# A change to a kernel

A Trainium2 kernel in Tile for eight cores. Each change is traced through the code before it is run; then its result is given, and at the end why.

## The inputs

From the reference program:

~~~python
D_MODEL = 1024
BATCH = 1
SEQ = 2048
DEPTH = 1
GDN_HEADS = 8
GDN_HEAD_DIM = 128
GDN_WIDTH = GDN_HEADS * GDN_HEAD_DIM
GDN_CONV = 4
CHUNK = 64
CONV_WIDTH = 1024
SHORT_CONV = 3
MIX_WIDTH = GDN_WIDTH + CONV_WIDTH
EPS = 1e-6
PROJ_SPLITS = (
    3 * GDN_WIDTH,
    GDN_WIDTH,
    GDN_HEADS,
    GDN_HEADS,
    CONV_WIDTH,
    CONV_WIDTH,
    CONV_WIDTH,
    CONV_WIDTH,
)
PROJ_WIDTH = sum(PROJ_SPLITS)
kernel_name = "hybrid_gdn_shortconv_block"
_drawn_inputs = setup_float32
def setup_float32(seed: int = 0) -> dict:
    key = jax.random.key(0)
    ks = jax.random.split(key, 12)
    f32 = jnp.float32
    x = jax.random.normal(ks[0], (BATCH, SEQ, D_MODEL), f32)
    norm_in_w = 1.0 + 0.02 * jax.random.normal(ks[1], (DEPTH, D_MODEL), f32)
    w_in = jax.random.normal(ks[2], (DEPTH, D_MODEL, PROJ_WIDTH), f32) * D_MODEL ** -0.5
    conv_qkv_w = jax.random.normal(ks[3], (DEPTH, GDN_CONV, 3 * GDN_WIDTH), f32) * GDN_CONV ** -0.5
    A_log = jnp.log(jax.random.uniform(ks[4], (DEPTH, GDN_HEADS), f32, minval=1.0, maxval=16.0))
    dt = jnp.exp(jax.random.uniform(ks[5], (DEPTH, GDN_HEADS), f32,
                                    minval=math.log(1e-3), maxval=math.log(1e-1)))
    dt_bias = dt + jnp.log(-jnp.expm1(-dt))
    gdn_norm_w = 1.0 + 0.02 * jax.random.normal(ks[6], (DEPTH, GDN_HEAD_DIM), f32)
    conv_w = jax.random.normal(ks[7], (DEPTH, SHORT_CONV, CONV_WIDTH), f32) * SHORT_CONV ** -0.5
    conv_b = 0.01 * jax.random.normal(ks[8], (DEPTH, CONV_WIDTH), f32)
    w_out = jax.random.normal(ks[9], (DEPTH, MIX_WIDTH, D_MODEL), f32) * MIX_WIDTH ** -0.5
    final_norm_w = 1.0 + 0.02 * jax.random.normal(ks[10], (D_MODEL,), f32)
    return {"x": x, "norm_in_w": norm_in_w, "w_in": w_in, "conv_qkv_w": conv_qkv_w,
            "A_log": A_log, "dt_bias": dt_bias, "gdn_norm_w": gdn_norm_w,
            "conv_w": conv_w, "conv_b": conv_b, "w_out": w_out,
            "final_norm_w": final_norm_w}
def setup_float32(seed=0):
    import zlib
    import numpy as np
    out = dict(_drawn_inputs(seed))
    spreads = {}
    factors = {'norm_in_w': 2.811, 'gdn_norm_w': 7.763, 'conv_b': 8.0, 'final_norm_w': 2.923}
    for name, (base, spread) in spreads.items():
        noise = np.random.default_rng([zlib.crc32(name.encode()), seed]).standard_normal(out[name].shape)
        drawn = base * np.exp(spread * noise) if base else spread * noise
        out[name] = jnp.asarray(drawn.astype(out[name].dtype))
    for name, factor in factors.items():
        out[name] = (out[name] * factor).astype(out[name].dtype)
    return out
def setup_inputs():
    return {k: jnp.asarray(v).astype(jnp.bfloat16) for k, v in setup_float32(0).items()}
~~~

## The kernel

This version passes the check below. Lines that stand in the diff are not repeated here, as marked.

~~~python
from concourse import mybir
import concourse.bass as bass
BF = mybir.dt.bfloat16
F32 = mybir.dt.float32
I32 = mybir.dt.int32
AF = mybir.ActivationFunctionType
OP = mybir.AluOpType
GROUPS = [list(range(8))]
EPS = 1e-6
def input_shard_spec():
    return {}
def bc(ap, axis, n):
    u = ap.unsqueeze(axis)
    shp = list(u.shape)
    shp[axis] = n
    return u.to_broadcast(shp)
def kernel(tc, ins, outs):
    nc = tc.nc
    out = outs[0]
    x = ins["x"][0]
    w_in = ins["w_in"][0].rearrange("(k p) c -> p k c", p=128)
    w_out = ins["w_out"][0].rearrange("(k p) c -> p k c", p=128)
    cq = ins["conv_qkv_w"][0]
    cw = ins["conv_w"][0]
    pid = nc.sync.partition_id()
    from contextlib import ExitStack
    with ExitStack() as es:
        cst = es.enter_context(tc.sbuf_pool(name="cst", bufs=1))
        big = es.enter_context(tc.sbuf_pool(name="big", bufs=4))
        wk = es.enter_context(tc.sbuf_pool(name="wk", bufs=2))
# ... lines 31 to 73 stand in the diff
        nc.vector.tensor_copy(out=ident[:], in_=identf[:])
        uincl = cst.tile([128, 128], F32, name="uincl")
        nc.vector.tensor_tensor(out=uincl[:], in0=ji[:], in1=ii[:], op=OP.is_le)
        lstr = cst.tile([128, 128], F32, name="lstr")
        nc.vector.tensor_tensor(out=lstr[:], in0=ji[:], in1=ii[:], op=OP.is_gt)
        uinb = cst.tile([128, 128], BF, name="uinb")
        nc.vector.tensor_copy(out=uinb[:], in_=uincl[:])
        ustr = cst.tile([128, 128], F32, name="ustr")
        nc.vector.tensor_tensor(out=ustr[:], in0=ji[:], in1=ii[:], op=OP.is_lt)
        xu = cst.tile([128, 128], F32, name="xu")
        nc.vector.tensor_tensor(out=xu[:], in0=xi[:], in1=ustr[:], op=OP.mult)
        onef = cst.tile([128, 128], F32, name="onef")
        nc.vector.memset(onef[:], 1.0)
        oneb = cst.tile([128, 1], BF, name="oneb")
        nc.vector.memset(oneb[:], 1.0)
        nh = cst.tile([128, 8], F32, name="nh")
# ... lines 90 to 95 stand in the diff
            nc.vector.tensor_scalar(out=t[:], in0=xu[:], scalar1=float(2 ** l), scalar2=None, op0=OP.is_ge)
            gl.append(t)
        msk = []
        for l in range(7):
            t = cst.tile([128, 128], BF, name=f"msk{l}")
            nc.vector.tensor_tensor(out=t[:], in0=gl[l][:], in1=gl[l + 1][:], op=OP.subtract)
            msk.append(t)
        E = []
        for l in range(1, 7):
# ... lines 105 to 127 stand in the diff
            nc.vector.reciprocal(out=rstd[:, h:h + 1], in_=rstd[:, h:h + 1])
            xs = wk.tile([128, 1024], BF, tag="yo", name="xs", bufs=1)
            nc.vector.tensor_scalar(out=xs[:], in0=xt[h][:], scalar1=rstd[:, h:h + 1], scalar2=None, op0=OP.mult)
            pt = ps.tile([128, 8, 128], BF, tag="g", name="pt")
            for kb in range(8):
# ... lines 133 to 143 stand in the diff
        pre = cst.tile([128, 2, 8], F32, name="pre")
        gsend = cst.tile([128, 8, 2, 2], F32, name="gsend")
        gall = cst.tile([128, 8, 2, 2], F32, name="gall")
        nc.vector.tensor_tensor(out=pre[:], in0=pg[:, :, 8:16], in1=bc(dtb[:], 1, 2), op=OP.add)
        nc.scalar.activation(out=pre[:], in_=pre[:], func=AF.Softplus)
        th = cst.tile([128, 2, 8], F32, name="th")
        nc.scalar.activation(out=th[:], in_=pg[:, :, 0:8], func=AF.Tanh, scale=0.5)
        nc.scalar.activation(out=negA[:], in_=alg[:], func=AF.Exp)
        nc.vector.tensor_scalar(out=gsend[:, :, :, 0].rearrange("p s h -> p h s"), in0=th[:], scalar1=0.5, scalar2=0.5, op0=OP.mult, op1=OP.add)
        nc.vector.scalar_tensor_tensor(out=gsend[:, :, :, 1].rearrange("p s h -> p h s"), in0=pre[:], scalar=-1.0, in1=bc(negA[:], 1, 2), op0=OP.mult, op1=OP.mult)
        with tc.collective(replica_groups=GROUPS, shared_outs=[gall[:]], sems=1, stream="gate") as cc:
# ... lines 155 to 160 stand in the diff
        nc.vector.tensor_copy(out=gv[:].rearrange("p (h r) -> p h r", h=2), in_=gall[:, :, :, 1].rearrange("p r h -> p h r"))
        pgc = ps.tile([128, 3, 16], F32, tag="g", name="pgc")
        mm(pgc[:, 0, :], uincl[:], gv[:])
        mm(pgc[:, 1, :], lstr[:], gv[:])
# ... lines 165 to 170 stand in the diff
            pd = ps.tile([128, 4, 128], F32, tag="g", name="pd")
            pe = ps.tile([128, 4, 128], F32, tag="lev", bufs=1, name="pe")
            for n in range(4):
                c = sb * 4 + n
                lg = wk.tile([128, 128], F32, name="lg")
# ... lines 176 to 297 stand in the diff
                for m in range(2):
# ... lines 299 to 306 stand in the diff
                pqm = ps.tile([128, 2, 2, 128], F32, tag="g", name="pqm")
                s2 = slice(n2 * 2, n2 * 2 + 2)
                for m in range(2):
                    n = n2 * 2 + m
# ... lines 311 to 429 stand in the diff
~~~

## The check

Each version is built for the chip and then run in the instruction-level simulator with its race detector on. The run must end, and the outputs must be finite and agree with the reference within bounds. A version can fail by a data race, a semaphore race, a deadlock, NaN or inf, wrong values, a read of memory that it has not written, or a refusal by the build. The simulator fills memory that was never written with NaN and refuses most reads of bytes that still belong to an earlier tile. Tile gives a tile its slot at its first write; tiles of one tag take their slots in the order in which the code first writes them, while other ready work may be reordered; a deadlock over slots is found when the kernel is built. The race detector takes semaphore waits and drains, with what follows from them, as order. Queue order serves between TensorE's matmuls and transposes, except in the row-tile case below; on another engine it does not order a compute instruction's write after an earlier compute instruction's read, whatever the distance. It also counts as data races, when nothing orders them, two engines on one PSUM bank and 32-partition quadrant, reads included; two matmuls from different row tiles of one tiling mode into one bank and quadrant; and two Pool instructions in which different Q7 cores both read or both write the same 16 partitions, the cores being counted from each operand's start partition. A wait on an engine's compute instruction covers its earlier compute instructions. Most reads of SBUF or PSUM bytes last written under another tensor's name are refused, padding included.

## Change 1, to the kernel above

~~~diff
--- before.py
+++ after.py
@@ -31,43 +31,37 @@
         ps = es.enter_context(tc.psum_pool(name="ps", bufs=2))
         def mm(o, l, r, start=True, stop=True, **kw):
             return nc.tensor.matmul(o, lhsT=l, rhs=r, start=start, stop=stop, **kw)
-        xt = [cst.tile([128, 1024], BF, name=f"xt{h}") for h in range(2)]
+        xt = [cst.tile([128, 1024], BF, name="xt0"), wk.tile([128, 1024], BF, tag="yt", name="xt1", bufs=1)]
         nc.sync.dma_start(out=xt[0][:], in_=x[bass.ds(pid * 128, 128), :])
         prm = cst.tile([32, 128], BF, name="prm")
         nc.vector.memset(prm[:], 0.0)
-        nc.sync.dma_start(out=prm[0:8, :], in_=ins["norm_in_w"][0].rearrange("(k p) -> k p", p=128))
+        prn = cst.tile([32, 128], BF, name="prn")
+        nc.vector.memset(prn[:], 0.0)
+        nc.scalar.dma_start(out=prn[0:8, :], in_=ins["norm_in_w"][0].rearrange("(k p) -> k p", p=128))
+        nc.scalar.dma_start(out=prn[8:9, :], in_=ins["gdn_norm_w"][:, :])
         wab = cst.tile([128, 8, 16], BF, name="wab")
-        nc.sync.dma_start(out=wab[:], in_=w_in[:, :, 4096:4112])
+        nc.scalar.dma_start(out=wab[:], in_=w_in[:, :, 4096:4112])
         dtb = cst.tile([128, 8], BF, name="dtb")
-        nc.sync.dma_start(out=dtb[:], in_=ins["dt_bias"][:, :].to_broadcast([128, 8]))
+        nc.scalar.dma_start(out=dtb[:], in_=ins["dt_bias"][:, :].to_broadcast([128, 8]))
         alg = cst.tile([128, 8], BF, name="alg")
-        nc.sync.dma_start(out=alg[:], in_=ins["A_log"][:, :].to_broadcast([128, 8]))
+        nc.scalar.dma_start(out=alg[:], in_=ins["A_log"][:, :].to_broadcast([128, 8]))
+        nc.sync.dma_start(out=xt[1][:], in_=x[bass.ds(pid * 128 + 1024, 128), :])
+        nc.sync.dma_start(out=prm[8:20, :], in_=cq[:, :].rearrange("j (b c) -> j b c", b=3)[:, :, bass.ds(pid * 128, 128)])
+        nc.sync.dma_start(out=prm[20:23, :], in_=cw[:, bass.ds(pid * 128, 128)])
+        nc.sync.dma_start(out=prm[23:24, :], in_=ins["conv_b"][:, bass.ds(pid * 128, 128)])
         COLS = [0, 1024, 2048, 3072, 6160, 5136, 4112, 7184]
         W = [cst.tile([128, 8, 128], BF, name=f"w{i}") for i in range(8)]
         def loadw(i):
-            nc.sync.dma_start(out=W[i][:], in_=w_in[:, :, bass.ds(pid * 128 + COLS[i], 128)])
+            return nc.sync.dma_start(out=W[i][:], in_=w_in[:, :, bass.ds(pid * 128 + COLS[i], 128)])
+        loadw(1)
         loadw(0)
-        loadw(1)
-        loadw(2)
-        nc.sync.dma_start(out=prm[8:20, :], in_=cq[:, :].rearrange("j (b c) -> j b c", b=3)[:, :, bass.ds(pid * 128, 128)])
-        nc.sync.dma_start(out=prm[20:23, :], in_=cw[:, bass.ds(pid * 128, 128)])
-        nc.sync.dma_start(out=prm[23:24, :], in_=ins["conv_b"][:, bass.ds(pid * 128, 128)])
-        nc.sync.dma_start(out=prm[24:25, :], in_=ins["gdn_norm_w"][:, :])
-        loadw(3)
-        nc.sync.dma_start(out=xt[1][:], in_=x[bass.ds(pid * 128 + 1024, 128), :])
-        for i in range(4, 8):
-            loadw(i)
-        fnw = cst.tile([128, 1024], BF, name="fnw")
-        nc.sync.dma_start(out=fnw[:], in_=ins["final_norm_w"][:].unsqueeze(0).to_broadcast([128, 1024]))
-        wo = cst.tile([128, 16, 1024], BF, name="wo")
-        for i in range(4):
-            nc.sync.dma_start(out=wo[:, 4 * i:4 * i + 4, :], in_=w_out[:, 4 * i:4 * i + 4, :])
         ji = cst.tile([128, 128], I32, name="ji")
         ii = cst.tile([128, 128], I32, name="ii")
         nc.gpsimd.iota(ji[:], [[0, 128]], base=0, channel_multiplier=1)
         nc.gpsimd.iota(ii[:], [[1, 128]], base=0, channel_multiplier=0)
         xi = cst.tile([128, 128], I32, name="xi")
         nc.vector.tensor_tensor(out=xi[:], in0=ji[:], in1=ii[:], op=OP.bitwise_xor)
+        pairi = cst.tile([128, 128], I32, name="pairi")
         identf = cst.tile([128, 128], F32, name="identf")
         nc.vector.tensor_tensor(out=identf[:], in0=ji[:], in1=ii[:], op=OP.is_equal)
         ident = cst.tile([128, 128], BF, name="ident")
@@ -90,6 +84,9 @@
         nc.vector.memset(nh[:], -0.5)
         epst = cst.tile([128, 1], F32, name="epst")
         nc.vector.memset(epst[:], EPS)
+        pair = cst.tile([128, 128], F32, name="pair")
+        nc.vector.tensor_single_scalar(out=pairi[:], in_=xi[:], scalar=63, op=OP.bitwise_and)
+        nc.vector.tensor_scalar(out=pair[:], in0=pairi[:], scalar1=0.0, scalar2=None, op0=OP.is_equal)
         gl = []
         for l in range(8):
             t = cst.tile([128, 128], BF, name=f"gge{l}")
@@ -105,23 +102,33 @@
             t = cst.tile([128, 4, 128], BF, name=f"E{l}")
             nc.gpsimd.tensor_copy(out=t[:], in_=bc(ident[:], 1, 4))
             E.append(t)
+        pn = ps.tile([128, 32], BF, tag="g", name="pn")
+        nc.tensor.transpose(pn[:], prn[:], ident[0:32, 0:32])
+        nw = cst.tile([128, 16], F32, name="nw")
+        nc.vector.tensor_copy(out=nw[:], in_=pn[:, 0:16])
+        gnw = nw[:, 8:9]
         pp = ps.tile([128, 32], BF, tag="g", name="pp")
         nc.tensor.transpose(pp[:], prm[:], ident[0:32, 0:32])
         par_t = cst.tile([128, 32], F32, name="par_t")
         nc.vector.tensor_copy(out=par_t[:], in_=pp[:])
-        nw = par_t[:, 0:8]
         def cqw(b, j):
             return par_t[:, 8 + j * 3 + b:9 + j * 3 + b]
         def cww(j):
             return par_t[:, 20 + j:21 + j]
         cbb = par_t[:, 23:24]
-        gnw = par_t[:, 24:25]
         ss = cst.tile([128, 2], F32, name="ss")
         rstd = cst.tile([128, 2], F32, name="rstd")
         mine = [cst.tile([128, 8, 128], BF, name=f"mine{h}") for h in range(2)]
         ev = [[big.tile([128, 8, 4, 128], BF, tag="big", name=f"ev{h}{g}") for g in range(2)] for h in range(2)]
         junk = cst.tile([128, 1024], BF, name="junk")
         pg = ps.tile([128, 2, 16], F32, tag="o", bufs=1, name="pg")
+        mine_inst = [[None, None], [None, None]]
+        def gather(h, g):
+            sl = slice(4 * g, 4 * g + 4)
+            with tc.collective(replica_groups=GROUPS, shared_outs=[ev[h][g][:]], sems=1, stream=f"ag{h}{g}") as cc:
+                (recv,) = cc.sems
+                inc = cc.remote_dma_broadcast_einops(ev[h][g][:].rearrange("p r k t -> p r (k t)"), mine[h][:, sl, :].rearrange("p k t -> p (k t)"), remote_sem=recv, repeat="R p f -> S p R f")
+                cc.wait_inc(recv, inc, acquire=[ev[h][g][:]])
         for h in range(2):
             nc.scalar.activation(out=junk[:], in_=xt[h][:], func=AF.Square, accum_out=ss[:, h:h + 1])
             nc.scalar.activation(out=rstd[:, h:h + 1], in_=ss[:, h:h + 1], func=AF.Sqrt, scale=1.0 / 1024, bias=epst[:])
@@ -133,11 +140,9 @@
                 nc.tensor.transpose(pt[:, kb, :], xs[:, kb * 128:(kb + 1) * 128], ident[:])
             for g in range(2):
                 sl = slice(4 * g, 4 * g + 4)
-                nc.vector.tensor_tensor(out=mine[h][:, sl, :], in0=pt[:, sl, :], in1=bc(nw[:, sl], 2, 128), op=OP.mult)
-                with tc.collective(replica_groups=GROUPS, shared_outs=[ev[h][g][:]], sems=1, stream=f"ag{h}{g}") as cc:
-                    (recv,) = cc.sems
-                    inc = cc.remote_dma_broadcast_einops(ev[h][g][:].rearrange("p r k t -> p r (k t)"), mine[h][:, sl, :].rearrange("p k t -> p (k t)"), remote_sem=recv, repeat="R p f -> S p R f")
-                    cc.wait_inc(recv, inc, acquire=[ev[h][g][:]])
+                mine_inst[h][g] = nc.vector.tensor_tensor(out=mine[h][:, sl, :], in0=pt[:, sl, :], in1=bc(nw[:, sl], 2, 128), op=OP.mult)
+                if h == 0:
+                    gather(h, g)
             for kb in range(8):
                 mm(pg[:, h, :], mine[h][:, kb, :], wab[:, kb, :], start=(kb == 0), stop=(kb == 7))
         negA = cst.tile([128, 8], F32, name="negA")
@@ -155,6 +160,27 @@
             (recv,) = cc.sems
             inc = cc.remote_dma_broadcast_einops(gall[:].rearrange("p r h k -> p r (h k)"), gsend[:].rearrange("p r h k -> p r (h k)"), remote_sem=recv, rearrange="R P S F -> S P R F")
             cc.wait_inc(recv, inc, acquire=[gall[:]])
+        gather(1, 0)
+        gather(1, 1)
+        def after(inst, dep):
+            tc.add_manual_dep(inst.ins, dep.ins.name, mybir.DependencyInfo(mybir.DependencyClass.Sync, mybir.DependencyReason.DATA), reason="order")
+        after(loadw(2), mine_inst[0][1])
+        loadw(3)
+        after(loadw(4), mine_inst[1][1])
+        for i in range(5, 8):
+            loadw(i)
+        fnw = cst.tile([128, 1024], BF, name="fnw")
+        nc.sync.dma_start(out=fnw[:], in_=ins["final_norm_w"][:].unsqueeze(0).to_broadcast([128, 1024]))
+        fnw2 = cst.tile([128, 512], BF, name="fnw2")
+        xr = [cst.tile([128, 512], BF, name=f"xr{q}") for q in range(2)]
+        for hf in range(2):
+            pr, sl = slice(hf * 64, hf * 64 + 64), slice(hf * 512, hf * 512 + 512)
+            nc.sync.dma_start(out=fnw2[pr, :], in_=ins["final_norm_w"][sl].unsqueeze(0).to_broadcast([64, 512]))
+            for q in range(2):
+                nc.sync.dma_start(out=xr[q][pr, :], in_=x[bass.ds(pid * 64 + 1024 + q * 512, 64), sl])
+        wo = cst.tile([128, 16, 1024], BF, name="wo")
+        for i in range(4):
+            nc.sync.dma_start(out=wo[:, 4 * i:4 * i + 4, :], in_=w_out[:, 4 * i:4 * i + 4, :])
         beta = cst.tile([128, 16], F32, name="beta")
         gv = cst.tile([128, 16], F32, name="gv")
         nc.vector.tensor_copy(out=beta[:].rearrange("p (h r) -> p h r", h=2), in_=gall[:, :, :, 0].rearrange("p r h -> p h r"))
@@ -165,6 +191,7 @@
         mm(pgc[:, 2, :], onef[:], gv[:])
         eg3 = cst.tile([128, 3, 16], F32, name="eg3")
         nc.scalar.activation(out=eg3[:], in_=pgc[:], func=AF.Exp)
+        last_exp = [None]
         DT = cst.tile([128, 16, 128], BF, name="DT")
         EGB = cst.tile([128, 16, 128], BF, name="EGB")
         for sb in range(4):
@@ -176,122 +203,160 @@
                 nc.vector.tensor_scalar(out=lg[:], in0=lstr[:], scalar1=gv[:, c:c + 1], scalar2=None, op0=OP.mult)
                 mm(pd[:, n, :], lg[:], uincl[:])
                 mm(pe[:, n, :], gv[:, c:c + 1].to_broadcast([128, 128]), uincl[:])
-            dtmp = wk.tile([128, 4, 128], BF, name="dtmp")
+            dtmp = wk.tile([128, 4, 128], BF, tag="sq", name="dtmp")
             nc.scalar.activation(out=dtmp[:], in_=pd[:], func=AF.Exp)
-            nc.scalar.activation(out=EGB[:, sb * 4:sb * 4 + 4, :], in_=pe[:], func=AF.Exp)
+            last_exp[0] = nc.scalar.activation(out=EGB[:, sb * 4:sb * 4 + 4, :], in_=pe[:], func=AF.Exp)
             nc.vector.tensor_tensor(out=DT[:, sb * 4:sb * 4 + 4, :], in0=dtmp[:], in1=bc(uinb[:], 1, 4), op=OP.mult)
         Sf = cst.tile([128, 128], F32, name="Sf")
-        mixo = [cst.tile([128, 8, 128], BF, name=f"mixo{h}") for h in range(2)]
-        mixc = [cst.tile([128, 8, 128], BF, name=f"mixc{h}") for h in range(2)]
-        allo = [cst.tile([128, 8, 128], BF, name=f"allo{h}") for h in range(2)]
-        allc = [cst.tile([128, 8, 128], BF, name=f"allc{h}") for h in range(2)]
-        def proj(blk, sb, bufs=2):
+        NT = [128, 64, 64]
+        mixo = [cst.tile([128, 8, NT[q]], BF, name=f"mixo{q}") for q in range(3)]
+        mixc = [cst.tile([128, 8, NT[q]], BF, name=f"mixc{q}") for q in range(3)]
+        allo = [cst.tile([128, 8, NT[q]], BF, name=f"allo{q}") for q in range(3)]
+        allc = [cst.tile([128, 8, NT[q]], BF, name=f"allc{q}") for q in range(3)]
+        def mixslice(m, sb):
+            if sb < 2:
+                t = m[0][:, sb * 4:sb * 4 + 4, :]
+            else:
+                t = m[sb - 1][:]
+            return t.rearrange("p s t -> p (s t)")
+        def proj(blk, sb, res):
             h, r0 = sb // 2, (sb % 2) * 4
             p = ps.tile([128, 512], F32, tag="proj", name="pj")
+            res.append(p)
             for kb in range(8):
                 mm(p[:], W[blk][:, kb, :], ev[h][kb // 4][:, r0:r0 + 4, kb % 4, :], start=(kb == 0), stop=(kb == 7))
-            return p
+                if kb % 2 == 1:
+                    yield
         prevP = [None, None, None]
+        prevC = [None]
         Sb_prev = [None]
-        def gdn(sb):
-            h = sb // 2
-            E_ = E
-            cs = slice(sb * 4, sb * 4 + 4)
-            kq = wk.tile([128, 4, 2, 128], BF, name="kq")
-            kT = wk.tile([128, 4, 128], BF, name="kT")
-            vT = wk.tile([128, 4, 128], BF, name="vT", bufs=1)
+        st = [dict() for _ in range(4)]
+        def genA(sb):
+            d = st[sb]
+            kq = d["kq"] = wk.tile([128, 4, 2, 128], BF, name="kq")
+            kT = d["kT"] = wk.tile([128, 4, 128], BF, name="kT")
+            vT = d["vT"] = wk.tile([128, 4, 128], BF, name="vT", bufs=1)
             dst = [kq[:, :, 1, :], kT[:], vT[:]]
             for b in (1, 0, 2):
-                p = proj(b, sb)
+                r = []
+                yield from proj(b, sb, r)
                 P = wk.tile([128, 515], BF, name=f"P{b}")
                 if sb == 0:
                     nc.gpsimd.memset(P[:, 0:3], 0.0)
                 else:
                     nc.gpsimd.tensor_copy(out=P[:, 0:3], in_=prevP[b][:, 512:515])
                 prevP[b] = P
-                nc.scalar.activation(out=P[:, 3:515], in_=p[:], func=AF.Copy)
+                nc.scalar.activation(out=P[:, 3:515], in_=r[0][:], func=AF.Copy)
                 t = [wk.tile([128, 512], BF, name=f"t{j}") for j in range(4)]
                 for j in range(4):
                     nc.vector.tensor_scalar(out=t[j][:], in0=P[:, j:j + 512], scalar1=cqw(b, j), scalar2=None, op0=OP.mult)
+                    if j % 2 == 1:
+                        yield
                 nc.vector.tensor_tensor(out=t[0][:], in0=t[0][:], in1=t[1][:], op=OP.add)
                 nc.vector.tensor_tensor(out=t[2][:], in0=t[2][:], in1=t[3][:], op=OP.add)
+                yield
                 nc.vector.tensor_tensor(out=t[0][:], in0=t[0][:], in1=t[2][:], op=OP.add)
-                nc.scalar.activation(out=dst[b], in_=t[0][:].rearrange("p (n t) -> p n t", n=4), func=AF.Silu)
+                act = nc.scalar.activation(out=dst[b], in_=t[0][:].rearrange("p (n t) -> p n t", n=4), func=AF.Silu)
+                if sb == 0 and b == 1:
+                    tc.add_manual_dep(act.ins, last_exp[0].ins.name, mybir.DependencyInfo(mybir.DependencyClass.NoSync, mybir.DependencyReason.DATA), reason="table")
+                yield
+        def genZ(sb):
+            r = []
+            yield from proj(3, sb, r)
+            sz = st[sb]["sz"] = wk.tile([128, 512], BF, name="sz")
+            nc.scalar.activation(out=sz[:], in_=r[0][:], func=AF.Silu)
+            yield
+        def par(t, l, odd):
+            b = 2 ** l
+            return t.rearrange("p n (m e b) -> p n m e b", e=2, b=b)[:, :, :, odd, :]
+        def genB(sb):
+            d = st[sb]
+            kq, kT, vT = d["kq"], d["kT"], d["vT"]
+            cs = slice(sb * 4, sb * 4 + 4)
             qT = kq[:, :, 1, :]
             k2 = wk.tile([128, 4, 128], BF, tag="sq", name="k2")
             q2 = wk.tile([128, 4, 128], BF, tag="sq", name="q2")
             nc.scalar.activation(out=k2[:], in_=kT[:], func=AF.Square)
-            nc.scalar.activation(out=q2[:], in_=qT, func=AF.Square)
+            nc.gpsimd.tensor_tensor(out=q2[:], in0=qT, in1=qT, op=OP.mult)
+            qd = wk.tile([128, 4, 128], BF, name="qd")
+            nc.gpsimd.tensor_tensor(out=qd[:], in0=qT, in1=EGB[:, cs, :], op=OP.mult)
+            ptk = ps.tile([128, 2, 4, 128], BF, tag="g", name="ptk")
+            for n in range(4):
+                nc.tensor.transpose(ptk[:, 0, n, :], kT[:, n, :], ident[:])
+            yield
             pss = ps.tile([128, 8], F32, tag="g", name="pss")
             for n in range(4):
                 mm(pss[:, n:n + 1], k2[:, n, :], oneb[:])
-                mm(pss[:, 4 + n:5 + n], q2[:, n, :], oneb[:])
-            sk = wk.tile([128, 8], F32, name="sk")
-            nc.vector.tensor_scalar(out=sk[:], in0=pss[:], scalar1=EPS, scalar2=None, op0=OP.add)
+            sk = wk.tile([128, 4], F32, name="sk")
+            nc.vector.tensor_scalar(out=sk[:], in0=pss[:, 0:4], scalar1=EPS, scalar2=None, op0=OP.add)
             rk = wk.tile([128, 4], F32, name="rk")
-            nc.gpsimd.tensor_tensor(out=rk[:], in0=sk[:, 0:4], in1=nh[:, 0:4], op=OP.pow)
-            cv = wk.tile([128, 4], F32, name="cv")
+            nc.gpsimd.tensor_tensor(out=rk[:], in0=sk[:], in1=nh[:, 0:4], op=OP.pow)
+            vk = wk.tile([128, 4, 2, 128], BF, name="vk")
+            UAK = wk.tile([128, 4, 3, 128], BF, name="UAK")
+            for n in range(4):
+                nc.scalar.activation(out=UAK[:, n, 2, :], in_=ptk[:, 0, n, :], func=AF.Copy, scale=eg3[:, 1, sb * 4 + n:sb * 4 + n + 1])
+                if n % 2 == 1:
+                    yield
+            rc = wk.tile([128, 4], F32, name="rc")
+            nc.vector.reciprocal(out=rc[:], in_=sk[:])
             cn = wk.tile([128, 4], F32, name="cn")
             cnb = wk.tile([128, 4], BF, name="cnb")
             ce = wk.tile([128, 4], F32, name="ce")
+            cv = wk.tile([128, 4], F32, name="cv")
+            nc.vector.scalar_tensor_tensor(out=cnb[:], in0=rc[:], scalar=-1.0, in1=beta[:, cs], op0=OP.mult, op1=OP.mult)
+            pcb = ps.tile([128, 4, 128], F32, tag="g", name="pcb")
+            for n in range(4):
+                mm(pcb[:, n, :], cnb[:, n:n + 1].to_broadcast([128, 128]), ident[:])
+            nc.vector.scalar_tensor_tensor(out=cn[:], in0=rc[:], scalar=-1.0, in1=beta[:, cs], op0=OP.mult, op1=OP.mult)
+            nc.vector.tensor_tensor(out=ce[:], in0=cn[:], in1=eg3[:, 0, cs], op=OP.mult)
+            yield
+            nc.vector.tensor_tensor(out=kq[:, :, 0, :], in0=pcb[:], in1=kT[:], op=OP.mult)
             nc.vector.tensor_tensor(out=cv[:], in0=rk[:], in1=beta[:, cs], op=OP.mult)
-            nc.vector.scalar_tensor_tensor(out=cn[:], in0=rk[:], scalar=-1.0, in1=cv[:], op0=OP.mult, op1=OP.mult)
-            nc.vector.tensor_copy(out=cnb[:], in_=cn[:])
-            nc.vector.tensor_tensor(out=ce[:], in0=cn[:], in1=eg3[:, 0, cs], op=OP.mult)
-            ptk = ps.tile([128, 2, 4, 128], BF, tag="g", name="ptk")
-            for n in range(4):
-                nc.tensor.transpose(ptk[:, 0, n, :], kT[:, n, :], ident[:])
-            for n in range(4):
-                nc.tensor.transpose(ptk[:, 1, n, :], vT[:, n, :], ident[:])
-            vk = wk.tile([128, 4, 2, 128], BF, name="vk")
-            UAK = wk.tile([128, 4, 3, 128], BF, name="UAK")
-            nc.vector.tensor_tensor(out=UAK[:, :, 2, :], in0=ptk[:, 0], in1=bc(eg3[:, 1, cs], 2, 128), op=OP.mult)
-            nc.vector.tensor_tensor(out=vk[:, :, 1, :], in0=ptk[:, 0], in1=bc(ce[:], 2, 128), op=OP.mult)
-            nc.vector.tensor_tensor(out=vk[:, :, 0, :], in0=ptk[:, 1], in1=bc(cv[:], 2, 128), op=OP.mult)
-            pcb = ps.tile([128, 4, 128], F32, tag="g", name="pcb")
-            for n in range(4):
-                mm(pcb[:, n, :], cnb[:, n:n + 1].to_broadcast([128, 128]), ident[:])
-            nc.vector.tensor_tensor(out=kq[:, :, 0, :], in0=pcb[:], in1=kT[:], op=OP.mult)
+            yield
             for n2 in range(2):
                 pkk = ps.tile([128, 2, 2, 128], F32, tag="g", name="pkk")
                 for m in range(2):
                     n = n2 * 2 + m
                     mm(pkk[:, m], kT[:, n, :], kq[:, n])
                 nc.vector.tensor_tensor(out=UAK[:, n2 * 2:n2 * 2 + 2, 0:2, :], in0=pkk[:], in1=bc(DT[:, sb * 4 + n2 * 2:sb * 4 + n2 * 2 + 2, :], 2, 2), op=OP.mult)
-            Um = []
-            for l in range(7):
-                u = wk.tile([128, 4, 128], BF, name=f"Um{l}", bufs=1)
-                nc.gpsimd.tensor_tensor(out=u[:], in0=UAK[:, :, 0, :], in1=bc(msk[l][:], 1, 4), op=OP.mult)
-                Um.append(u)
+                yield
+            Um = [wk.tile([128, 4, 128], BF, name=f"Um{l}", bufs=1) for l in range(7)]
             R = wk.tile([128, 4, 128], BF, name="R")
             T = wk.tile([128, 4, 128], BF, name="T")
+            nc.vector.tensor_tensor(out=Um[0][:], in0=UAK[:, :, 0, :], in1=bc(msk[0][:], 1, 4), op=OP.mult)
             nc.vector.tensor_tensor(out=R[:], in0=Um[0][:], in1=bc(ident[:], 1, 4), op=OP.add)
+            for l in range(1, 7):
+                nc.gpsimd.tensor_tensor(out=Um[l][:], in0=UAK[:, :, 0, :], in1=bc(msk[l][:], 1, 4), op=OP.mult)
+            yield
             nc.vector.transpose(out=T[:].rearrange("p a b -> p (a b)"), in_=R[:].rearrange("p a b -> p (a b)"))
-            def par(t, l, odd):
-                b = 2 ** l
-                nb = 128 // (2 * b)
-                return t.rearrange("p n (m e b) -> p n m e b", e=2, b=b)[:, :, :, odd, :]
+            for n in range(4):
+                nc.tensor.transpose(ptk[:, 1, n, :], vT[:, n, :], ident[:])
+            yield
+            for n in range(4):
+                nc.scalar.activation(out=vk[:, n, 1, :], in_=ptk[:, 0, n, :], func=AF.Copy, scale=ce[:, n:n + 1])
+                nc.scalar.activation(out=vk[:, n, 0, :], in_=ptk[:, 1, n, :], func=AF.Copy, scale=cv[:, n:n + 1])
+                if n % 2 == 1:
+                    yield
             for l in range(1, 7):
                 b = 2 ** l
                 nb = 64 // b
-                Et = E_[l - 1]
+                Et = E[l - 1]
                 pe_ = ps.tile([128, 4, nb, b], F32, tag="lev", bufs=1, name="pe_")
                 for n in range(4):
                     mm(pe_[:, n], Um[l][:, n, :], par(T[:], l, 0)[:, n])
-                idb = ident[:].rearrange("p (m e b) -> p m e b", e=2, b=b)[:, :, 0, :]
-                if nb == 1:
-                    nc.vector.tensor_tensor(out=Et[:, :, 0:64], in0=pe_[:, :, 0, :], in1=bc(ident[:, 0:64], 1, 4), op=OP.add)
-                else:
-                    for n in range(4):
-                        nc.vector.tensor_tensor(out=par(Et[:], l, 0)[:, n], in0=pe_[:, n], in1=idb, op=OP.add)
+                idb = bc(ident[:].rearrange("p (m e b) -> p m e b", e=2, b=b)[:, :, 0, :], 1, 4)
+                nc.vector.tensor_tensor(out=par(Et[:], l, 0), in0=pe_[:], in1=idb, op=OP.add)
+                yield
                 ptr = ps.tile([128, 2, 4, nb, b], F32, tag="levtr", bufs=1, name="ptr")
                 for n in range(4):
-                    mm(ptr[:, 0, n], Et[:, n, :], par(R[:], l, 1)[:, n])
                     if l < 6:
                         mm(ptr[:, 1, n], R[:, n, :], par(Et[:], l, 0)[:, n])
-                nc.scalar.activation(out=par(R[:], l, 1).rearrange("p n m b -> p (n m) b"), in_=ptr[:, 0].rearrange("p n m b -> p (n m) b"), func=AF.Copy)
+                for n in range(4):
+                    mm(ptr[:, 0, n], Et[:, n, :], par(R[:], l, 1)[:, n])
                 if l < 6:
                     nc.scalar.activation(out=par(T[:], l, 0).rearrange("p n m b -> p (n m) b"), in_=ptr[:, 1].rearrange("p n m b -> p (n m) b"), func=AF.Copy)
+                nc.scalar.activation(out=par(R[:], l, 1).rearrange("p n m b -> p (n m) b"), in_=ptr[:, 0].rearrange("p n m b -> p (n m) b"), func=AF.Copy)
+                yield
             uw = wk.tile([128, 4, 2, 128], BF, name="uw")
             for n2 in range(2):
                 puw = ps.tile([128, 2, 2, 128], F32, tag="g", name="puw")
@@ -299,8 +364,7 @@
                     n = n2 * 2 + m
                     mm(puw[:, m], R[:, n, :], vk[:, n])
                 nc.scalar.activation(out=uw[:, n2 * 2:n2 * 2 + 2], in_=puw[:], func=AF.Copy)
-            qd = wk.tile([128, 4, 128], BF, name="qd")
-            nc.vector.tensor_tensor(out=qd[:], in0=qT, in1=EGB[:, cs, :], op=OP.mult)
+                yield
             QP = wk.tile([128, 4, 128], BF, name="QP")
             MT = wk.tile([128, 4, 128], BF, name="MT")
             for n2 in range(2):
@@ -311,119 +375,171 @@
                     mm(pqm[:, m], uw[:, n, 1, :], UAK[:, n, 1:3, :])
                 nc.vector.tensor_tensor(out=QP[:, s2, :], in0=pqm[:, :, 0, :], in1=qd[:, s2, :], op=OP.add)
                 nc.scalar.activation(out=MT[:, s2, :], in_=pqm[:, :, 1, :], func=AF.Copy)
+                yield
+            d.update(q2=q2, UAK=UAK, uw=uw, QP=QP, MT=MT)
+        def genC(sb):
+            d = st[sb]
+            UAK, uw, QP, MT, q2 = d["UAK"], d["uw"], d["QP"], d["MT"], d["q2"]
             po = ps.tile([128, 4, 128], F32, tag="o", bufs=1, name="po")
             for n in range(4):
                 c = sb * 4 + n
                 Sb = Sb_prev[0]
+                if c < 15:
+                    pS = ps.tile([128, 128], F32, tag="S", bufs=1, name="pS")
+                    mm(pS[:], UAK[:, n, 2, :], uw[:, n, 0, :], start=True, stop=(c == 0))
+                    Sn = wk.tile([128, 128], BF, name="Sn")
+                    if c == 0:
+                        nc.vector.tensor_copy(out=Sn[:], in_=pS[:])
+                        nc.vector.tensor_copy(out=Sf[:], in_=pS[:])
+                    else:
+                        mm(pS[:], MT[:, n, :], Sb[:], start=False, stop=True)
+                        nc.vector.scalar_tensor_tensor(out=Sn[:], in0=Sf[:], scalar=eg3[:, 2, c:c + 1], in1=pS[:], op0=OP.mult, op1=OP.add)
+                        nc.vector.scalar_tensor_tensor(out=Sf[:], in0=Sf[:], scalar=eg3[:, 2, c:c + 1], in1=pS[:], op0=OP.mult, op1=OP.add)
+                    Sb_prev[0] = Sn
                 mm(po[:, n, :], uw[:, n, 0, :], UAK[:, n, 1, :], start=True, stop=(c == 0))
                 if c > 0:
                     mm(po[:, n, :], Sb[:], QP[:, n, :], start=False, stop=True)
-                if c == 15:
-                    break
-                pS = ps.tile([128, 128], F32, tag="S", bufs=1, name="pS")
-                mm(pS[:], UAK[:, n, 2, :], uw[:, n, 0, :], start=True, stop=(c == 0))
-                Sn = wk.tile([128, 128], BF, name="Sn")
-                if c == 0:
-                    nc.vector.tensor_copy(out=Sn[:], in_=pS[:])
-                    nc.vector.tensor_copy(out=Sf[:], in_=pS[:])
-                else:
-                    mm(pS[:], MT[:, n, :], Sb[:], start=False, stop=True)
-                    nc.vector.scalar_tensor_tensor(out=Sn[:], in0=Sf[:], scalar=eg3[:, 2, c:c + 1], in1=pS[:], op0=OP.mult, op1=OP.add)
-                    nc.vector.scalar_tensor_tensor(out=Sf[:], in0=Sf[:], scalar=eg3[:, 2, c:c + 1], in1=pS[:], op0=OP.mult, op1=OP.add)
-                Sb_prev[0] = Sn
-            pz = proj(3, sb)
-            sz = wk.tile([128, 4, 128], BF, name="sz")
-            nc.scalar.activation(out=sz[:].rearrange("p a b -> p (a b)"), in_=pz[:], func=AF.Silu)
+                yield
+            sz = d["sz"]
             o2 = wk.tile([128, 4, 128], BF, tag="sq", name="o2")
             nc.scalar.activation(out=o2[:], in_=po[:], func=AF.Square)
-            oz = wk.tile([128, 4, 128], BF, name="oz", bufs=1)
-            nc.vector.scalar_tensor_tensor(out=oz[:].rearrange("p a b -> p (a b)"), in0=po[:].rearrange("p a b -> p (a b)"), scalar=gnw, in1=sz[:].rearrange("p a b -> p (a b)"), op0=OP.mult, op1=OP.mult)
-            pso = ps.tile([128, 4], F32, tag="g", name="pso")
+            oz = wk.tile([128, 512], BF, name="oz", bufs=1)
+            nc.vector.scalar_tensor_tensor(out=oz[:], in0=po[:].rearrange("p a b -> p (a b)"), scalar=gnw, in1=sz[:], op0=OP.mult, op1=OP.mult)
+            yield
+            pso = ps.tile([128, 8], F32, tag="g", name="pso")
             for n in range(4):
                 mm(pso[:, n:n + 1], o2[:, n, :], oneb[:])
+                mm(pso[:, 4 + n:5 + n], q2[:, n, :], oneb[:])
             mo = wk.tile([128, 4], F32, name="mo")
-            nc.vector.tensor_scalar(out=mo[:], in0=sk[:, 4:8], scalar1=128.0 * 128.0 * EPS, scalar2=None, op0=OP.mult)
-            nc.vector.tensor_tensor(out=mo[:], in0=pso[:], in1=mo[:], op=OP.add)
+            nc.vector.tensor_scalar(out=mo[:], in0=pso[:, 4:8], scalar1=EPS, scalar2=128.0 * 128.0 * EPS, op0=OP.add, op1=OP.mult)
+            nc.vector.tensor_tensor(out=mo[:], in0=pso[:, 0:4], in1=mo[:], op=OP.add)
+            yield
             ro = wk.tile([128, 4], F32, name="ro")
             nc.gpsimd.tensor_tensor(out=ro[:], in0=mo[:], in1=nh[:, 0:4], op=OP.pow)
             rob = wk.tile([128, 4], BF, name="rob")
             nc.vector.tensor_scalar(out=rob[:], in0=ro[:], scalar1=float(128.0 ** 0.5), scalar2=None, op0=OP.mult)
-            pro = ps.tile([128, 4, 128], F32, tag="g", name="pro")
-            for n in range(4):
-                mm(pro[:, n, :], rob[:, n:n + 1].to_broadcast([128, 128]), ident[:])
-            s0 = (sb % 2) * 4
-            nc.vector.tensor_tensor(out=mixo[h][:, s0:s0 + 4, :], in0=pro[:], in1=oz[:], op=OP.mult)
-        prevC = [None]
-        def convb(sb):
-            h = sb // 2
-            s0 = (sb % 2) * 4
-            ph = proj(4, sb)
+            yield
+            pro = ps.tile([128, 512], F32, tag="g", name="pro")
+            for n in range(4):
+                mm(pro[:, n * 128:n * 128 + 128], rob[:, n:n + 1].to_broadcast([128, 128]), ident[:])
+            nc.vector.tensor_tensor(out=mixslice(mixo, sb), in0=pro[:], in1=oz[:], op=OP.mult)
+            yield
+            if sb > 0:
+                a2a(allo[sb - 1], mixo[sb - 1], f"ao{sb}")
+        def genD(sb):
+            r = []
+            yield from proj(4, sb, r)
             hc = wk.tile([128, 512], BF, name="hc", bufs=1)
-            nc.scalar.activation(out=hc[:], in_=ph[:], func=AF.Copy)
-            pc = proj(5, sb)
+            nc.scalar.activation(out=hc[:], in_=r[0][:], func=AF.Copy)
+            yield from proj(5, sb, r)
             C = wk.tile([128, 514], BF, name="C")
             if sb == 0:
                 nc.gpsimd.memset(C[:, 0:2], 0.0)
             else:
                 nc.gpsimd.tensor_copy(out=C[:, 0:2], in_=prevC[0][:, 512:514])
             prevC[0] = C
-            nc.vector.tensor_tensor(out=C[:, 2:514], in0=pc[:], in1=hc[:], op=OP.mult)
-            t = [wk.tile([128, 512], BF, tag=f"t{j}", name=f"ct{j}") for j in range(3)]
+            nc.vector.tensor_tensor(out=C[:, 2:514], in0=r[1][:], in1=hc[:], op=OP.mult)
+            yield
+            t = [wk.tile([128, 512], BF, name=f"ct{j}", tag=f"t{j}") for j in range(3)]
             nc.vector.tensor_scalar(out=t[0][:], in0=C[:, 0:512], scalar1=cww(0), scalar2=cbb, op0=OP.mult, op1=OP.add)
             nc.vector.tensor_scalar(out=t[1][:], in0=C[:, 1:513], scalar1=cww(1), scalar2=None, op0=OP.mult)
+            yield
             nc.vector.tensor_scalar(out=t[2][:], in0=C[:, 2:514], scalar1=cww(2), scalar2=None, op0=OP.mult)
             nc.vector.tensor_tensor(out=t[0][:], in0=t[0][:], in1=t[1][:], op=OP.add)
+            yield
             nc.vector.tensor_tensor(out=t[0][:], in0=t[0][:], in1=t[2][:], op=OP.add)
-            pb = proj(6, sb)
+            yield from proj(6, sb, r)
             y = wk.tile([128, 512], BF, name="y", bufs=1)
-            nc.vector.tensor_tensor(out=y[:], in0=pb[:], in1=t[0][:], op=OP.mult)
-            pzc = proj(7, sb)
-            szc = wk.tile([128, 512], BF, name="szc")
-            nc.scalar.activation(out=szc[:], in_=pzc[:], func=AF.Silu)
-            nc.vector.tensor_tensor(out=mixc[h][:, s0:s0 + 4, :].rearrange("p a b -> p (a b)"), in0=y[:], in1=szc[:], op=OP.mult)
+            nc.vector.tensor_tensor(out=y[:], in0=r[2][:], in1=t[0][:], op=OP.mult)
+            yield from proj(7, sb, r)
+            szc = wk.tile([128, 512], BF, name="szc", bufs=1)
+            nc.scalar.activation(out=szc[:], in_=r[3][:], func=AF.Silu)
+            nc.vector.tensor_tensor(out=mixslice(mixc, sb), in0=y[:], in1=szc[:], op=OP.mult)
+            yield
+            if sb > 0:
+                a2a(allc[sb - 1], mixc[sb - 1], f"ac{sb}")
         def a2a(dst, src, name):
             with tc.collective(replica_groups=GROUPS, shared_outs=[dst[:]], sems=1, stream=name) as cc:
                 (recv,) = cc.sems
                 inc = cc.remote_dma_broadcast_einops(dst[:], src[:], remote_sem=recv, rearrange="R P S F -> S P R F")
                 cc.wait_inc(recv, inc, acquire=[dst[:]])
-        def outproj(h):
-            yt = wk.tile([128, 1024], F32, name="yt", bufs=1)
+        def send_out(og, yo, name):
+            with tc.collective(replica_groups=GROUPS, shared_outs=[og[:]], sems=1, stream=name) as cc:
+                (recv,) = cc.sems
+                inc = cc.remote_dma_broadcast_einops(og[:], yo, remote_sem=recv, repeat="R p f -> S p R f")
+                cc.wait_inc(recv, inc, acquire=[og[:]])
+        def rms_scale(total_ap):
+            s2 = wk.tile([128, 1], F32, name="s2")
+            nc.vector.tensor_scalar(out=s2[:], in0=total_ap, scalar1=1.0 / 1024, scalar2=EPS, op0=OP.mult, op1=OP.add)
+            s3 = wk.tile([128, 1], F32, name="s3")
+            nc.gpsimd.tensor_tensor(out=s3[:], in0=s2[:], in1=nh[:, 0:1], op=OP.pow)
+            return s3
+        def genO0():
+            yt = wk.tile([128, 1024], F32, tag="yt", name="yt", bufs=1)
             for hf in range(2):
                 p = ps.tile([128, 512], F32, tag="proj", name="pout")
                 sl = slice(hf * 512, hf * 512 + 512)
-                for r in range(8):
-                    mm(p[:], allc[h][:, r, :], wo[:, 8 + r, sl], start=(r == 0), stop=False)
-                for r in range(8):
-                    mm(p[:], allo[h][:, r, :], wo[:, r, sl], start=False, stop=(r == 7))
-                nc.vector.tensor_tensor(out=yt[:, sl], in0=p[:], in1=xt[h][:, sl], op=OP.add)
+                for r in range(16):
+                    src = allc[0] if r < 8 else allo[0]
+                    mm(p[:], src[:, r % 8, :], wo[:, (r + 8) % 16, sl], start=(r == 0), stop=(r == 15))
+                    if r % 2 == 1:
+                        yield
+                nc.vector.tensor_tensor(out=yt[:, sl], in0=p[:], in1=xt[0][:, sl], op=OP.add)
+                yield
             s1 = wk.tile([128, 1], F32, name="s1")
-            jk = junk
-            nc.scalar.activation(out=jk[:], in_=yt[:], func=AF.Square, accum_out=s1[:])
-            s2 = wk.tile([128, 1], F32, name="s2")
-            nc.vector.tensor_scalar(out=s2[:], in0=s1[:], scalar1=1.0 / 1024, scalar2=EPS, op0=OP.mult, op1=OP.add)
-            s3 = wk.tile([128, 1], F32, name="s3")
-            nc.gpsimd.tensor_tensor(out=s3[:], in0=s2[:], in1=nh[:, 0:1], op=OP.pow)
+            nc.scalar.activation(out=junk[:], in_=yt[:], func=AF.Square, accum_out=s1[:])
+            s3 = rms_scale(s1[:])
+            yield
             yo = wk.tile([128, 1024], BF, tag="yo", name="yo", bufs=1)
-            nc.vector.scalar_tensor_tensor(out=yo[:], in0=yt[:], scalar=s3[:], in1=fnw[:], op0=OP.mult, op1=OP.mult)
             for hf in range(2):
                 sl = slice(hf * 512, hf * 512 + 512)
-                og = big.tile([128, 8, 512], BF, tag="big", name=f"og{h}{hf}")
-                with tc.collective(replica_groups=GROUPS, shared_outs=[og[:]], sems=1, stream=f"og{h}{hf}") as cc:
-                    (recv,) = cc.sems
-                    inc = cc.remote_dma_broadcast_einops(og[:], yo[:, sl], remote_sem=recv, repeat="R p f -> S p R f")
-                    cc.wait_inc(recv, inc, acquire=[og[:]])
-                nc.sync.dma_start(out=out[0, h * 1024:(h + 1) * 1024, sl].rearrange("(r p) d -> p r d", p=128), in_=og[:])
-        gdn(0)
-        gdn(1)
-        a2a(allo[0], mixo[0], "ao0")
-        gdn(2)
-        gdn(3)
-        a2a(allo[1], mixo[1], "ao1")
-        convb(0)
-        convb(1)
-        a2a(allc[0], mixc[0], "ac0")
-        outproj(0)
-        convb(2)
-        convb(3)
-        a2a(allc[1], mixc[1], "ac1")
-        outproj(1)
+                nc.vector.scalar_tensor_tensor(out=yo[:, sl], in0=yt[:, sl], scalar=s3[:], in1=fnw[:, sl], op0=OP.mult, op1=OP.mult)
+                og = big.tile([128, 8, 512], BF, tag="big", name=f"og{hf}")
+                send_out(og, yo[:, sl], f"og{hf}")
+                nc.sync.dma_start(out=out[0, 0:1024, sl].rearrange("(r p) d -> p r d", p=128), in_=og[:])
+                yield
+        def genO(q):
+            p = ps.tile([128, 512], F32, tag="proj", name="pout")
+            for src, base in ((allc[q], 8), (allo[q], 0)):
+                for r in range(8):
+                    for hf in range(2):
+                        mm(p[hf * 64:hf * 64 + 64, :], src[:, r, :], wo[:, base + r, hf * 512:hf * 512 + 512], start=(base == 8 and r == 0), stop=(base == 0 and r == 7))
+                    if r % 2 == 1:
+                        yield
+            yt = wk.tile([128, 512], F32, tag="yt", name="yt2", bufs=1)
+            nc.vector.tensor_tensor(out=yt[:], in0=p[:], in1=xr[q - 1][:], op=OP.add)
+            s1 = wk.tile([128, 1], F32, name="s1")
+            nc.scalar.activation(out=junk[:, 0:512], in_=yt[:], func=AF.Square, accum_out=s1[:])
+            yield
+            pt1 = ps.tile([128, 1], F32, tag="g", name="pt1")
+            mm(pt1[:], pair[:], s1[:])
+            s3 = rms_scale(pt1[:])
+            yield
+            yo = wk.tile([128, 512], BF, tag="yo", name="yo2", bufs=1)
+            nc.vector.scalar_tensor_tensor(out=yo[:], in0=yt[:], scalar=s3[:], in1=fnw2[:], op0=OP.mult, op1=OP.mult)
+            og = big.tile([128, 8, 512], BF, tag="big", name=f"ogq{q}")
+            send_out(og, yo[:], f"ogq{q}")
+            for hf in range(2):
+                nc.sync.dma_start(out=out[0, 512 + q * 512:1024 + q * 512, hf * 512:hf * 512 + 512].rearrange("(r p) d -> p r d", p=64), in_=og[hf * 64:hf * 64 + 64, :, :])
+            yield
+        def run(*gens):
+            live = [[g, 0, n] for g, n in gens]
+            while live:
+                live.sort(key=lambda e: (e[1] + 0.5) / e[2])
+                e = live[0]
+                try:
+                    next(e[0])
+                    e[1] += 1
+                except StopIteration:
+                    live.remove(e)
+        def seq(*gs):
+            for g in gs:
+                yield from g
+        nA, nZ, nB, nC, nD, nO0, nO = 27, 5, 26, 8, 23, 21, 11
+        run((genA(0), nA))
+        run((genB(0), nB), (seq(genA(1), genZ(0), genD(0)), nA + nZ + nD))
+        run((genB(1), nB), (genC(0), nC), (seq(genA(2), genZ(1), genD(1)), nA + nZ + nD))
+        run((genB(2), nB), (genC(1), nC), (seq(genA(3), genZ(2), genD(2)), nA + nZ + nD))
+        run((genB(3), nB), (genC(2), nC), (seq(genZ(3), genD(3), genO0()), nZ + nD + nO0))
+        run((genC(3), nC), (genO(1), nO))
+        run((genO(2), nO))
~~~

### Trace

1. Hunks in order.
 - Loads: `xt[1]` moves to wk tag "yt" (bufs=1); new `prn`; small loads go to `nc.scalar`; W loads are reordered; `pairi`/`pair` are added.
 - Parameters: `pn` (PSUM tag "g") feeds `nw`/`gnw`. The `gather` calls for h=1 move after the gate collective; `after` adds edges.
 - New `fnw2` and `xr`. `dtmp` joins tag "sq".
 - mixo/mixc/allo/allc become three pieces of widths 128, 64, 64.
 - `gdn`/`convb` become generators genA, genZ, genB, genC, genD. `q2` stays alive into genC. `ptk` is held longer in "g".
 - Output: `genO0`, plus `genO(q)` with two 64-partition halves. `run` interleaves.

2. Are the parameters written before they are read? `prn` is memset, then rows 0:8 and 8:9 are loaded, and `pn` transposes all 32 rows. `nw` copies columns 0:16, and `gnw = nw[:, 8:9]` is row 8. `prm` is memset whole, and rows 8 to 23 are loaded. All bytes are written under their own names.

3. Does "yt" (bufs=1) collide? `xt1` is written by its DMA and last read by the `xs` scaling for h=1. `yt` comes first in genO0, and `yt2` in genO(1) after that run. The residual for the second half now reads `xr`, not `xt[1]`, so `xt1` is dead by then.

4. Do the token indices agree? For sb=2, `mixslice` flattens [128, 8, 64]: 512 tokens, with rank r taking tokens 1024+64r on. `xr[0]` reads rows `pid * 64 + 1024`, and the store for q=1 covers 1024:1536 as (r, p=64). For q=2 the base is 1536 on both sides. For sb 0 and 1, `mixo[0]` holds slots 0:4 and 4:8 of 128. These match.

5. Does genO's accumulation survive? `p[0:64]` and `p[64:128]` lie in one bank but in quadrants 0-1 and 2-3. The Trainium skill's page on PSUM gives a `first_mm` clear the bank × written quadrants, so each half's start leaves the other's bits alone. K is 128 for both, so no row tiles differ. `pair` is 1 where i xor j is 0 or 64, so `pt1` sums the two halves on both partitions. That is right.

6. Is the merged level add legal? `par(Et[:], l, 0)` is [128, 4, nb, b] and `idb` broadcasts over n: three free dims. The UAK product has the same number (2, 2, 128) with a broadcast inside. At most one input, `pe_`, is in PSUM. It is legal in form.

7. PSUM total: proj 2, g 2, o 1, lev 1, levtr 1 (2·4·64·4 = 2048 bytes), S 1, which makes 8 banks. In "g", `ptk` holds one slot from the start of genB until the `vk` copies. pss, pcb and pkk rotate through the other, each drained by VectorE without needing `ptk` to be freed. genC's pso also passes through this slot.

8. Slots of "sq". Its users are `dtmp`, `k2`, `q2` and `o2`, all `wk.tile(..., tag="sq")` with the pool's bufs=2. Previously k2 and q2 were both finished by the pss matmuls of the same sb. Now q2's only reader is in genC:
 `mm(pso[:, 4 + n:5 + n], q2[:, n, :], oneb[:])`.
 How many are live at once?

9. Hand run. The second run traces genB(0): k2(0) takes slot a, q2(0) slot b. The pss matmuls free a; b stays held, because q2(0)'s only reader is in genC(0). The third run starts genB(1) (n=26), genC(0) (n=8) and the genA chain (n=55). First keys are 0.5/26 = 0.019, 0.5/8 = 0.0625 and 0.5/55 = 0.009, so genB(1) traces k2(1) and q2(1) in its first step, ahead of genC(0)'s first.
 `o2` of genC(0) is in its fifth step, at key 4.5/8 = 0.5625. First-write order in the tag is therefore k2(0), q2(0), k2(1), q2(1), o2(0).

10. Slots again. k2(1) takes a. q2(1) must wait for a slot; k2(1)'s four pss matmuls do not need q2(1), so a is freed and q2(1) takes it. Now a = q2(1), whose reader is in genC(1) in the fourth run, and b = q2(0), whose readers are the pso matmuls of genC(0). o2(0) is next and has no slot until b is released.

11. What releases b? The four q2 matmuls into `pso`. The loop issues `mm(pso[:, n:n+1], o2[:, n, :], oneb[:])` before each of them. Could the q2 matmuls go first? They write other columns and do not read o2. However, both sit in one tile and one bank, where two TensorE writes are kept in queue order, and `pso` gets its slot at its first write, which the code makes the o2 matmul for n=0. On that order, q2(0) waits for the o2 matmul, that waits for o2's Square, and the Square waits for q2(0)'s slot: a cycle.

12. Could a be freed instead? q2(1) is read by genC(1), whose `pso` comes after that of genC(0) in tag "g", and `po` of genC(1) needs the single "o" bank, which genC(0) frees only after `o2` and `oz` have read it. So slot a cannot be freed before o2(0) exists. The cycle has no other exit.

13. Other rotations, briefly. `big` has four slots: og0 and og1 follow ev[0], and ogq1 and ogq2 follow ev[1], whose last readers (genZ(3), genD(3)) precede genO(1). `vT` (bufs=1) of sb+1 waits for the transposes of sb, which do not depend on it. UAK, uw, QP and MT hold two stages with bufs=2, enough for genB(sb+1) beside genC(sb).

14. Weighing: the indices, parameters and PSUM halves hold. The fault found is in tag "sq": three tiles, q2(0), q2(1) and o2(0), must be alive together in two slots. It is certain if the matmuls into `pso` keep their written order; only a reordering of the q2 matmuls ahead of the o2 ones would avoid it. A slot cycle is found at the build, before any value. The forecast is a deadlock.

Verdict before the run: it deadlocks (chance of passing: 22 in 100).

### Result

The version deadlocked.

~~~text
concourse.bass_interp.DeadlockException: Deadlock detected!
Tile o2_1097 (needed by I-1098, InstActivation from kernel.py::405) is waiting for a slot of tag 'sq' of pool 'wk' (bufs=2); all of that tag's slots are held by q2_530, q2_868.
Tile ogq1_2158 (needed by I-2160, InstRemoteDMABroadcastHostgenTriggerAnt from kernel.py::467) is waiting for a slot of tag 'big' of pool 'big' (bufs=4); all of that tag's slots are held by ev10_225, ev11_226, og0_2018, og1_2026.
Tile qd_1675 (needed by I-1676, InstTensorTensor from kernel.py::282) is waiting for a slot of tag 'qd' (without tag= or offset=, a tile's tag is its name) of pool 'wk' (bufs=2); all of that tag's slots are held by qd_1271, qd_871.
Tile sz_1475 (needed by I-1476, InstActivation from kernel.py::267) is waiting for a slot of tag 'sz' (without tag= or offset=, a tile's tag is its name) of pool 'wk' (bufs=2); all of that tag's slots are held by sz_1073, sz_704.
Tile vT_1263 (needed by I-1440, InstActivation from kernel.py::259) is waiting for a slot of tag 'vT' (without tag= or offset=, a tile's tag is its name) of pool 'wk' (bufs=1); all of that tag's slots are held by vT_863.
Tile pj_1714 (needed by I-1715, InstMatmult from kernel.py::33) is waiting for a slot of tag 'proj' of pool 'ps' (bufs=2); all of that tag's slots are held by pj_1455, pj_1668.
If the tiles on a line above must be live at the same time, raise bufs= for their tag or give some of them another tag.
Core 0, ins I-1100, InstTensorScalarPtr from kernel.py::407 deadlocked waiting for instruction I-1098, InstActivation from kernel.py::405 to complete in instruction I-1100
Core 0, ins I-1143, InstMatmult from kernel.py::33 deadlocked waiting for instruction I-1098, InstActivation from kernel.py::405 to complete in instruction I-1143
Core 0, ins I-1144, InstMatmult from kernel.py::33 deadlocked waiting for instruction I-1143, InstMatmult from kernel.py::33 to start in instruction I-1144
[cut]
~~~

## Trying a fix

Steps 8 to 12 found this fault: `o2_1097`, needed by I-1098, is genC(0)'s `o2`; `q2_530` and `q2_868` are q2(0) and q2(1), holding both `sq` slots. A repair must give o2 a slot outside `sq`; one buffer suffices, since each `pso` group releases it before the next o2.

~~~diff
--- before.py
+++ after.py
@@ -402,5 +402,5 @@
                 yield
             sz = d["sz"]
-            o2 = wk.tile([128, 4, 128], BF, tag="sq", name="o2")
+            o2 = wk.tile([128, 4, 128], BF, name="o2", bufs=1)
             nc.scalar.activation(out=o2[:], in_=po[:], func=AF.Square)
             oz = wk.tile([128, 512], BF, name="oz", bufs=1)
~~~

With o2 apart, q2(0) is released by genC(0)'s pso matmuls, so k2(2) and then q2(2) find a slot; q2(1) and k2(3) repeat the pattern. The patch adds 1024 bytes per partition. A count of the tiles gives about 211,600 of about 212,800 bytes, close but inside. The other waiting tags follow from this stall. The remaining risk is a race or a value fault that the build's deadlock hid. Chance of passing: 77 in 100.

The patched version passed the check.

The pass confirms that moving `o2` out of `sq` breaks the cycle; no chip ran it. It cures the fault and keeps the later reading of `q2`; with one buffer, each `o2` waits for the `pso` matmuls that read the one before. It gives up 1024 bytes per partition; no other printed place needs the mend. "A repair must give o2 a slot outside `sq`" is too strong: giving `q2` its own two-buffer tag would also break this cycle. The space total was not reported by the run.

## Why change 1 failed

The rule is the check's own: a tile gets its slot at its first write, in code order within a tag. A slot comes free only after its tile's last access, here its last reader. Before the change, `gdn(sb)` read both k2 and q2 into `pss` ahead of `o2`, and `dtmp` had its own tag. So neither `k2` nor `q2` waited for a reader that stood behind the `o2` of the same sb.

On a chip. The build stops while the instructions are being ordered, so no program exists and nothing reaches a chip.

The trace in hindsight. Step 9 decided it, by running the keys of the kernel's own `run` function to the order of first writes; its quotients recount correctly. Steps 10 to 12 hold.

Step 11 left one point open, whether the matmuls into `pso` keep their written order, and step 14 carried it into the forecast as the only escape. The message supports that order: I-1144 waits for I-1143 to start, and I-1143 waits for I-1098.

The failing run stopped before any value and could not settle steps 2 to 6 and 13. The patched version leaves the lines that they examine as they were and passed, so no fault that the check finds lay there.

To carry over. When a software-pipelining change moves a tile's last reader into a later stage, list the tag's first writes in interleaved order and count how many tiles of the tag are live at once against bufs, including any whose release waits behind an instruction that needs a new slot of the same tag.
